# A change to a kernel

A Trainium2 kernel in Tile. Each change is traced through the code before it is run; then its result is given, and at the end why.

## The inputs

From the reference program:

~~~python
D_MODEL = 2048
BATCH = 1
SEQ = 256
DEPTH = 1
MLSTM_HEADS = 8
MLSTM_QK_DIM = 128
MLSTM_V_DIM = 256
MLSTM_QK_WIDTH = MLSTM_HEADS * MLSTM_QK_DIM
MLSTM_V_WIDTH = MLSTM_HEADS * MLSTM_V_DIM
CHUNK = 64
CONV_WIDTH = D_MODEL
CONV_GROUPS = 16
CONV_K = 3
EPS = 1e-6
SPLIT_WIDTHS = (
    MLSTM_QK_WIDTH, MLSTM_QK_WIDTH,
    MLSTM_V_WIDTH, MLSTM_V_WIDTH, MLSTM_V_WIDTH,
    MLSTM_HEADS, MLSTM_HEADS,
    CONV_WIDTH, CONV_WIDTH, CONV_WIDTH, CONV_WIDTH,
    D_MODEL, D_MODEL,
)
IN_WIDTH = sum(SPLIT_WIDTHS)
kernel_name = "hybrid_mlstm_shortconv_gated_block"
_drawn_inputs = setup_inputs
def setup_inputs(seed: int = 0) -> dict:
    key = jax.random.key(seed)
    ks = jax.random.split(key, 16)
    d = D_MODEL
    nrm = jax.random.normal
    x = nrm(ks[0], (BATCH, SEQ, d), jnp.float32)
    c = nrm(ks[1], (BATCH, d), jnp.float32)
    norm1_w = 1.0 + 0.05 * nrm(ks[2], (DEPTH, d), jnp.float32)
    w_ada = 0.3 * d ** -0.5 * nrm(ks[3], (DEPTH, d, 3 * d), jnp.float32)
    b_ada = 0.02 * nrm(ks[4], (DEPTH, 3 * d), jnp.float32)
    w_in = d ** -0.5 * nrm(ks[5], (DEPTH, d, IN_WIDTH), jnp.float32)
    b_in = 0.02 * nrm(ks[6], (DEPTH, IN_WIDTH), jnp.float32)
    offs = _split_offsets()
    f_off = offs[6]
    b_in = b_in.at[:, f_off:f_off + MLSTM_HEADS].add(jnp.linspace(3.0, 6.0, MLSTM_HEADS, dtype=jnp.float32))
    conv_w = CONV_K ** -0.5 * nrm(ks[7], (DEPTH, CONV_K, CONV_WIDTH), jnp.float32)
    headnorm_w = 1.0 + 0.05 * nrm(ks[8], (DEPTH, MLSTM_V_WIDTH), jnp.float32)
    w_proj_a = MLSTM_V_WIDTH ** -0.5 * nrm(ks[9], (DEPTH, MLSTM_V_WIDTH, d), jnp.float32)
    w_proj_b = CONV_WIDTH ** -0.5 * nrm(ks[10], (DEPTH, CONV_WIDTH, d), jnp.float32)
    w_out = d ** -0.5 * nrm(ks[11], (DEPTH, d, d), jnp.float32)
    normf_w = 1.0 + 0.05 * nrm(ks[12], (d,), jnp.float32)
    return {"x": x, "c": c, "norm1_w": norm1_w, "w_ada": w_ada, "b_ada": b_ada,
            "w_in": w_in, "b_in": b_in, "conv_w": conv_w, "headnorm_w": headnorm_w,
            "w_proj_a": w_proj_a, "w_proj_b": w_proj_b, "w_out": w_out, "normf_w": normf_w}
def setup_inputs(seed=0):
    import zlib
    import numpy as np
    out = dict(_drawn_inputs(seed))
    spreads = {}
    factors = {'norm1_w': 5.51, 'b_ada': 4.959, 'headnorm_w': 200.0}
    for name, (base, spread) in spreads.items():
        noise = np.random.default_rng([zlib.crc32(name.encode()), seed]).standard_normal(out[name].shape)
        drawn = base * np.exp(spread * noise) if base else spread * noise
        out[name] = __import__('jax').numpy.asarray(drawn.astype(out[name].dtype))
    for name, factor in factors.items():
        out[name] = (out[name] * factor).astype(out[name].dtype)
    return out
~~~

## The kernel

This version passes the check below.

~~~python
from collections import deque
from contextlib import ExitStack
import concourse.bass as bass
import concourse.tile as tile
from concourse import mybir
from concourse._compat import with_exitstack
F32 = mybir.dt.float32
F32R = mybir.dt.float32r
AF = mybir.ActivationFunctionType
ALU = mybir.AluOpType
PSUM = bass.MemoryType.PSUM
S, D, NH, DK, DV = 256, 2048, 8, 128, 256
EPS = 1e-6
OFF = {"qk": 0, "v": 2048, "o": 4096, "z": 6144, "if": 8192, "u": 8208, "B": 10256, "C": 12304,
       "zb": 14352, "gA": 16400, "gB": 18448}
COLS = ["n1", "b_shift", "b_scale", "b_gate", "qk", "gA", "gB", "u", "B", "C", "zb", "cw0", "cw1", "cw2"]
COL = {n: 16 * i for i, n in enumerate(COLS)}
NCOL = 16 * len(COLS) + 1
ROWS = ["c", "v", "o", "z", "hn", "nf"]
SEGMENTS = [("qk", 0, 2), ("v", 0, 4), ("o", 0, 6), ("z", 0, 9), ("gA", 0, 16),
            ("qk", 2, 16), ("v", 4, 16), ("o", 6, 16), ("z", 9, 16)]
FEATURE = ("qk", "gA")
KEEP = 4
def units():
    for grp, k0, k1 in SEGMENTS:
        for k in range(k0, k1):
            for half in range(2):
                yield ("outer", grp, k, half)
    for i in range(2):
        yield ("if", "if", i, 0)
    for j in range(4):
        for i in range(8):
            yield ("inner", "gB", j, i)
    for j in range(4):
        for grp in ("u", "C", "B", "zb"):
            for i in range(8):
                yield ("inner", grp, j, i)
    for j in range(4):
        for grp in ("yA", "yB"):
            for i in range(8):
                yield ("inner", grp, j, i)
    for k in range(16):
        for half in range(2):
            yield ("out", "out", k, half)
UNITS = list(units())
@with_exitstack
def body(ctx: ExitStack, tc: tile.TileContext, wu, wa, xT_d, x_d, cols_d, rows_d, out_d):
    nc = tc.nc
    act, dve, pool, pe, sync = nc.scalar, nc.vector, nc.gpsimd, nc.tensor, nc.sync
    slots = ctx.enter_context(tc.tile_pool(name="slots", bufs=1))
    wp = ctx.enter_context(tc.tile_pool(name="wp", bufs=1))
    ps = ctx.enter_context(tc.tile_pool(name="ps", bufs=2, space=PSUM))
    ctx.enter_context(tc.manual_schedule())
    RAW, AB, HL, HD = 6, 4, 3, 2
    def slot(tag, shape, name, dt=F32):
        return slots.tile(shape, dt, name=name, tag=tag)
    def psum(tag, name):
        return ps.tile([128, 2, 512], F32, name=name, tag=tag)
    def bcast_row(name, lo=0, n=D):
        return bass.AP(tensor=rows_d.tensor, offset=rows_d.offset + ROWS.index(name) * D + lo, ap=[[0, 128], [1, n]])
    cols = slot("cols", [128, NCOL], "cols")
    ident = slot("ident", [128, 128], "ident")
    ones = slot("ones", [128, 128], "ones")
    eps_c = slot("eps", [128, 1], "eps_c")
    dummy = slot("dummy", [128, 1], "dummy")
    def col(name, i, n=1):
        return cols[:, COL[name] + i:COL[name] + i + n]
    c_b = slot("cb", [128, D], "c_b")
    xT = slot("s2", [128, 16, S], "xT")
    sync.dma_start(c_b, bcast_row("c"))
    sync.dma_start(cols, cols_d)
    for i in range(4):
        sync.dma_start(xT[:, 4 * i:4 * i + 4, :], xT_d[:, 4 * i:4 * i + 4, :])
    dve.memset(ones, 1.0)
    dve.memset(eps_c, EPS)
    dve.memset(dummy, 1.0)
    pool.affine_select(ident, ones, pattern=[[-1, 128]], compare_op=ALU.is_equal, fill=0.0, base=0,
                       channel_multiplier=1)
    NU = len(UNITS)
    pieces = [(part, k, half) for k in range(16) for part in (1, 0) for half in range(2)]
    pieces += [(2, k, half) for k in range(16) for half in range(2)]
    stream = []
    nxt = 0
    due = 4.0
    for u in range(NU):
        while nxt < len(pieces) and nxt < due:
            stream.append(("a", nxt))
            nxt += 1
        stream.append(("w", u))
        due += 1.6 if u < 2 else 0.86
    raw, head, rest, ada = {}, {}, {}, {}
    state = {"issued": 0, "done": 0, "w": 0, "a": 0}
    def issue():
        while state["issued"] < len(stream):
            what, n = stream[state["issued"]]
            if what == "w":
                if n >= state["w"] + RAW:
                    return
                raw[n] = wp.tile([128, 1024], F32, name=f"raw{n}", tag="raw", bufs=RAW)
                sync.dma_start(raw[n], wu[n])
            else:
                if n >= state["a"] + AB:
                    return
                ada[n] = wp.tile([128, 1024], F32, name=f"ada{n}", tag="ada", bufs=AB)
                part, k, half = pieces[n]
                sync.dma_start(ada[n], wa[part, k, half])
            state["issued"] += 1
    issue()
    act.activation(c_b, c_b, AF.Silu)
    act.activation(dummy, dummy, AF.Sqrt)
    ssq = psum("g", "ssq")
    for k in range(16):
        sq = wp.tile([128, S], F32, name=f"sq{k}", tag="t1k", bufs=3)
        act.activation(sq, xT[:, k, :], AF.Square)
        pe.matmul(ssq[:, 0, :S], lhsT=ones, rhs=sq, start=(k == 0), stop=(k == 15))
    rstd_b = slot("rstd", [128, S], "rstd_b")
    act.activation(rstd_b, ssq[:, 0, :S], AF.Sqrt, bias=eps_c, scale=1.0 / D)
    dve.reciprocal(rstd_b, rstd_b)
    for k in range(16):
        pool.tensor_tensor(xT[:, k, :], xT[:, k, :], rstd_b, op=ALU.mult)
    bs1 = slot("bs1", [128, 16], "bs1")
    dve.tensor_scalar(bs1, cols[:, COL["b_scale"]:COL["b_scale"] + 16], 1.0, None, op0=ALU.add)
    hH = slot("s0", [128, 16, S], "hH", F32R)
    hL = slot("s1", [128, 16, S], "hL", F32R)
    acc = slot("acc", [128, 3, 16, 2], "acc")
    ab = slot("ab", [128, 2, 16], "ab")
    gate = slot("gate", [128, 16], "gate")
    def ada_piece(n):
        part, k, half = pieces[n]
        t = ada.pop(n)
        dve.scalar_tensor_tensor(t, t, 1.0, c_b[:, half * 1024:half * 1024 + 1024], op0=ALU.mult, op1=ALU.mult,
                                 accum_out=acc[:, part, k, half:half + 1])
        if part == 0 and half == 1:
            a, b = ab[:, 0, k:k + 1], ab[:, 1, k:k + 1]
            dve.scalar_tensor_tensor(a, acc[:, 1, k, 0:1], bs1[:, k:k + 1], acc[:, 1, k, 1:2], op0=ALU.add, op1=ALU.add)
            dve.tensor_tensor(a, a, col("n1", k), op=ALU.mult)
            dve.scalar_tensor_tensor(b, acc[:, 0, k, 0:1], col("b_shift", k), acc[:, 0, k, 1:2], op0=ALU.add, op1=ALU.add)
            act.activation(hH[:, k, :], xT[:, k, :], AF.Identity, bias=b, scale=a)
            hk = wp.tile([128, S], F32, name=f"h{k}", tag="t1k", bufs=3)
            act.activation(hk, xT[:, k, :], AF.Identity, bias=b, scale=a)
            dve.tensor_tensor(hL[:, k, :], hk, hH[:, k, :].bitcast(F32), op=ALU.subtract)
        if n == len(pieces) - 1:
            dve.tensor_tensor(gate, acc[:, 2, :, 0], acc[:, 2, :, 1], op=ALU.add)
            dve.tensor_tensor(gate, gate, cols[:, COL["b_gate"]:COL["b_gate"] + 16], op=ALU.add)
    keepH, keepL = {}, {}
    def split(n):
        kind, grp, k, half = UNITS[n]
        if kind == "out" and k >= 16 - KEEP:
            i = (k - (16 - KEEP)) * 2 + half
            h, l = keepH[i], keepL[i]
        else:
            h = wp.tile([128, 1024], F32R, name=f"wh{n}", tag="wh", bufs=HL)
            l = wp.tile([128, 1024], F32R, name=f"wl{n}", tag="wl", bufs=HL)
        r = raw.pop(n)
        act.activation(h, r, AF.Copy)
        dve.tensor_tensor(l, r, h.bitcast(F32), op=ALU.subtract)
        head[n], rest[n] = h, l
    def advance(upto):
        while state["done"] < len(stream):
            what, n = stream[state["done"]]
            if what == "w":
                if n > upto:
                    return
                split(n)
                state["w"] = n + 1
            else:
                ada_piece(n)
                state["a"] = n + 1
            state["done"] += 1
            issue()
    def mm_feature(tiles, w, j, sH, sL, k, first, last):
        wH, wL = w
        nb = 4 * len(tiles)
        for b in range(nb):
            o = tiles[b // 4].rearrange("p a (b n) -> p (a b) n", b=2)[:, b % 4, :]
            c = slice(j + 128 * b, j + 128 * b + 128)
            pe.matmul(o, lhsT=wH[:, c], rhs=sH[:, k, :], start=first and b % 2 == 0, stop=False, skip_group_check=True)
            pe.matmul(o, lhsT=wH[:, c], rhs=sL[:, k, :], start=False, stop=False, skip_group_check=True)
            pe.matmul(o, lhsT=wL[:, c], rhs=sH[:, k, :], start=False, stop=last and b % 2 == 1, skip_group_check=True)
    def mm_token(o, w, c0, aH, aL, k, t, first, last, banks=(0, 1)):
        wH, wL = w
        ts = slice(128 * t, 128 * t + 128)
        for a, ww, st, en in ((aH, wH, first, False), (aH, wL, False, False), (aL, wH, False, last)):
            for b in banks:
                pe.matmul(o[:, b, :], lhsT=a[:, k, ts], rhs=ww[:, c0 + 512 * b:c0 + 512 * b + 512], start=st, stop=en,
                          skip_group_check=True)
    fillers = deque()
    def run_fillers(n):
        for _ in range(min(n, len(fillers))):
            fillers.popleft()()
    dest = {}
    visits = {}
    def outer_begin(grp):
        if grp not in dest:
            tag = {"qk": "s3", "v": "s4", "o": "s5", "z": "s6", "gA": "s7"}[grp]
            if grp == "v":
                dest[grp] = slot(tag, [128, 2, NH, DV + 1], "v_ext")
                dve.memset(dest[grp][:, :, :, DV:DV + 1], 1.0)
            elif grp in FEATURE:
                dest[grp] = slot(tag, [128, 16, S], grp)
            else:
                dest[grp] = slot(tag, [128, 2, D], grp)
        visits[grp] = visits.get(grp, 0) + 1
    def outer_evac(grp, half, tiles):
        d = dest[grp]
        for i, p in enumerate(tiles):
            if grp in FEATURE:
                b0 = half * 8 + 4 * i
                pv = p.rearrange("p a (b n) -> p (a b) n", b=2)
                if visits[grp] == 1:
                    for b in range(4):
                        act.activation(d[:, b0 + b, :], pv[:, b, :], AF.Identity, bias=col(grp, b0 + b))
                else:
                    dve.tensor_tensor(d[:, b0:b0 + 4, :], pv, d[:, b0:b0 + 4, :], op=ALU.add)
            else:
                if grp == "v":
                    dd = d[:, i, 4 * half:4 * half + 4, :DV]
                    pv = p.rearrange("p a (b n) -> p (a b) n", b=2)
                else:
                    dd = d[:, i, half * 1024:half * 1024 + 1024]
                    pv = p.rearrange("p a n -> p (a n)")
                if visits[grp] == 1:
                    act.activation(dd, pv, AF.Copy)
                else:
                    dve.tensor_tensor(dd, pv, dd, op=ALU.add)
    def add_bias(grp):
        d = dest[grp]
        for half in range(2):
            bc = slot("bc", [128, 1024], f"bias_{grp}{half}")
            sync.dma_start(bc, bcast_row(grp, half * 1024, 1024))
            for i in range(2):
                if grp == "v":
                    dd = d[:, i, 4 * half:4 * half + 4, :DV]
                    bb = bc.rearrange("p (h n) -> p h n", h=4)
                else:
                    dd, bb = d[:, i, half * 1024:half * 1024 + 1024], bc
                pool.tensor_tensor(dd, dd, bb, op=ALU.add)
    def activate(d, func):
        def part(i):
            return lambda: act.activation(d[:, i], d[:, i], func)
        return [part(i) for i in range(d.shape[1])]
    def outer_after(grp, last_visit):
        if not last_visit:
            if grp not in FEATURE:
                add_bias(grp)
            return
        d = dest[grp]
        if grp == "o":
            dv = d.rearrange("p t (a n) -> p (t a) n", a=2)
            fillers.extend(activate(dv, AF.Sigmoid))
        elif grp == "gA":
            dv = d.rearrange("p (a b) n -> p a (b n)", b=4)
            fillers.extend(activate(dv, AF.Sigmoid))
        elif grp == "z":
            dv = d.rearrange("p t (a n) -> p (t a) n", a=2)
            fillers.extend(activate(dv, AF.Silu))
            def headnorm(half):
                def go():
                    bc = slot("bc", [128, 1024], f"hn{half}")
                    sync.dma_start(bc, bcast_row("hn", half * 1024, 1024))
                    for i in range(2):
                        dd = d[:, i, half * 1024:half * 1024 + 1024]
                        pool.tensor_tensor(dd, dd, bc, op=ALU.mult)
                return go
            fillers.extend([headnorm(0), headnorm(1)])
    ml = {}
    def gates_rows(pif):
        R = slot("cb", [NH, 8, S], "gate_rows")
        ml["R"] = R
        act.activation(R[:, 0, :], pif[0:NH, 0, :S], AF.Identity, bias=cols[0:NH, NCOL - 1:NCOL])
        act.activation(R[:, 1, :], pif[32:32 + NH, 0, :S], AF.Identity, bias=cols[32:32 + NH, NCOL - 1:NCOL])
    def gates_math():
        R = ml["R"]
        r = [R[:, i, :] for i in range(8)]
        def one():
            dve.tensor_scalar(r[2], r[1], -1.0, None, op0=ALU.mult)
            dve.tensor_tensor(r[3], r[1], r[2], op=ALU.max)
            act.activation(r[3], r[3], AF.Exp, scale=-1.0)
        def two():
            dve.tensor_scalar(r[4], r[3], 1.0, None, op0=ALU.add)
            act.activation(r[5], r[4], AF.Ln)
            dve.tensor_scalar(r[6], r[4], -1.0, None, op0=ALU.add)
            dve.tensor_tensor(r[6], r[3], r[6], op=ALU.subtract)
            dve.reciprocal(r[7], r[4])
        def three():
            dve.tensor_tensor(r[6], r[6], r[7], op=ALU.mult)
            dve.tensor_tensor(r[5], r[5], r[6], op=ALU.add)
            dve.scalar_tensor_tensor(r[1], r[1], 0.0, r[5], op0=ALU.min, op1=ALU.subtract)
            dve.memset(r[2], 0.0)
            dve.tensor_tensor_scan(r[3], r[1], r[2], 0.0, op0=ALU.add, op1=ALU.add)
        def four():
            dve.tensor_tensor(r[0], r[0], r[3], op=ALU.subtract)
            dve.tensor_tensor_scan(r[4], r[0], r[0], 0.0, op0=ALU.max, op1=ALU.max)
            dve.tensor_scalar(r[5], r[4], -1.0, None, op0=ALU.mult)
            dve.scalar_tensor_tensor(r[6], r[3], -1.0, r[4], op0=ALU.mult, op1=ALU.subtract)
        return [one, two, three, four]
    def gates_cols():
        R = ml["R"]
        pt = psum("a", "gates_t")
        for t in range(2):
            ts = slice(128 * t, 128 * t + 128)
            pe.transpose(pt[:, 0, t * 8:t * 8 + 8], R[:, 0, ts], ident[0:NH, 0:NH])
            pe.transpose(pt[:, 0, 16 + t * 8:24 + t * 8], R[:, 6, ts], ident[0:NH, 0:NH])
        gc = slot("gcols", [128, 2, 2, NH], "gcols")
        ml["a"], ml["enm"] = gc[:, 0], gc[:, 1]
        act.activation(gc[:, 0].rearrange("p t h -> p (t h)"), pt[:, 0, 0:16], AF.Copy)
        act.activation(gc[:, 1].rearrange("p t h -> p (t h)"), pt[:, 0, 16:32], AF.Exp)
        ml["ss"] = slot("ss", [128, 2, NH], "ss")
    def stage_a(h):
        qk = dest["qk"]
        p = psum("a", f"sc{h}")
        q, k = qk[:, h, :], qk[:, NH + h, :]
        pe.matmul(p[:, 0, 0:256], lhsT=k[:, 0:128], rhs=q, start=True, stop=False, skip_group_check=True)
        pe.matmul(p[:, 0, 256:384], lhsT=k[:, 128:256], rhs=q[:, 128:256], start=False, stop=True, skip_group_check=True)
        pe.matmul(p[:, 1, 0:256], lhsT=ident[0:NH, h:h + 1].to_broadcast([NH, 128]), rhs=ml["R"][:, 5, :],
                  start=True, stop=True)
        ml["p", h] = p
    def stage_b(h):
        p = ml.pop(("p", h))
        d = wp.tile([128, 3, 128], F32, name=f"d{h}", tag="dmat", bufs=3)
        df = d.rearrange("p a n -> p (a n)")
        for lo, hi, t in ((0, 256, 0), (256, 384, 1)):
            dve.tensor_scalar(df[:, lo:hi], p[:, 1, 128 * t:256], ml["a"][:, t, h:h + 1], 0.0, op0=ALU.add, op1=ALU.min)
        act.activation(df, df, AF.Exp)
        pool.affine_select(d[:, 0:3:2, :], d[:, 0:3:2, :], pattern=[[0, 2], [1, 128]], compare_op=ALU.is_ge,
                           fill=0.0, base=0, channel_multiplier=-1)
        dve.scalar_tensor_tensor(df, p[:, 0, 0:384], DK ** -0.5, df, op0=ALU.mult, op1=ALU.mult)
        ml["d", h] = d
    def stage_c(h):
        d = ml.pop(("d", h))
        v = dest["v"]
        p = psum("a", f"num{h}")
        n = DV + 1
        pe.matmul(p[:, 0, :n], lhsT=d[:, 0, :], rhs=v[:, 0, h, :], start=True, stop=True)
        pe.matmul(p[:, 1, :n], lhsT=d[:, 1, :], rhs=v[:, 0, h, :], start=True, stop=False)
        pe.matmul(p[:, 1, :n], lhsT=d[:, 2, :], rhs=v[:, 1, h, :], start=False, stop=True)
        ml["n", h] = p
    def stage_d(h):
        p = ml.pop(("n", h))
        o = dest["o"]
        dn = wp.tile([128, 2, 1], F32, name=f"dn{h}", tag="dn", bufs=2)
        den = p[:, :, DV:DV + 1]
        act.activation(dn, den, AF.Abs)
        dve.tensor_tensor(dn, dn, ml["enm"][:, :, h:h + 1], op=ALU.max)
        dve.reciprocal(dn, dn)
        for t in range(2):
            ov = o[:, t, h * DV:h * DV + DV]
            dve.scalar_tensor_tensor(ov, p[:, t, :DV], dn[:, t, :], ov, op0=ALU.mult, op1=ALU.mult)
            junk = wp.tile([128, S], F32, name=f"junk{h}{t}", tag="t1k", bufs=3)
            act.activation(junk, ov, AF.Square, accum_out=ml["ss"][:, t, h:h + 1])
    def stage_e():
        ss = ml["ss"]
        act.activation(ss, ss, AF.Sqrt, bias=eps_c, scale=1.0 / DV)
        dve.reciprocal(ss, ss)
    def stage_y(h):
        o, z, ss = dest["o"], dest["z"], ml["ss"]
        for t in range(2):
            c = slice(h * DV, h * DV + DV)
            dve.scalar_tensor_tensor(o[:, t, c], o[:, t, c], ss[:, t, h:h + 1], z[:, t, c], op0=ALU.mult, op1=ALU.mult)
    def stage_t(i):
        o = dest["o"]
        if i == 0:
            ml["haH"] = slot("s3", [128, 16, S], "haH", F32R)
            ml["haL"] = slot("s4", [128, 16, S], "haL", F32R)
        p = psum("a", f"yt{i}")
        pv = p.rearrange("p a (b n) -> p (a b) n", b=2)
        for b in range(4):
            for t in range(2):
                kb = 4 * i + b
                pe.transpose(pv[:, b, 128 * t:128 * t + 128], o[:, t, 128 * kb:128 * kb + 128], ident)
        hh, ll = ml["haH"][:, 4 * i:4 * i + 4, :], ml["haL"][:, 4 * i:4 * i + 4, :]
        act.activation(hh, pv, AF.Copy)
        dve.tensor_tensor(ll, pv, hh.bitcast(F32), op=ALU.subtract)
        if i == 3:
            ml["x"] = slot("s5", [128, 2, D], "x_res")
            sync.dma_start(ml["x"], x_d.rearrange("(t p) d -> p t d", p=128))
    def queue_mlstm():
        n = NH
        fillers.extend(gates_math())
        fillers.append(gates_cols)
        for i in range(n + 3):
            def step(i=i):
                if 0 <= i - 3 < n:
                    stage_d(i - 3)
                if 0 <= i - 2 < n:
                    stage_c(i - 2)
                if 0 <= i - 1 < n:
                    stage_b(i - 1)
                if i < n:
                    stage_a(i)
            fillers.append(step)
        fillers.append(stage_e)
        for h in range(NH):
            fillers.append(lambda h=h: stage_y(h))
        for i in range(4):
            fillers.append(lambda i=i: stage_t(i))
    hb = {}
    def operands(grp):
        if grp == "yA":
            return ml["haH"], ml["haL"]
        if grp == "yB":
            return hb["H"], hb["L"]
        return hH, hL
    def inner_evac(grp, j, p):
        pv = p.rearrange("p a (b n) -> p (a b) n", b=2)
        blocks = [4 * j + b for b in range(4)]
        js = slice(4 * j, 4 * j + 4)
        if grp == "gB":
            g = wp.tile([128, 4, S], F32, name=f"gB{j}", tag="ada", bufs=AB)
            hb["g", j] = g
            for b in range(4):
                act.activation(g[:, b, :], pv[:, b, :], AF.Identity, bias=col("gB", blocks[b]))
        elif grp == "u":
            if j == 0:
                hb["cv"] = slot("cb", [128, 2, 4, S], "conv_tmp")
            u = hb["cv"][:, 0]
            for b in range(4):
                act.activation(u[:, b, :], pv[:, b, :], AF.Identity, bias=col("u", blocks[b]))
        elif grp == "C":
            cu = slot("bc", [128, 4, S + 2], f"cu{j}")
            u, y = hb["cv"][:, 0], hb["cv"][:, 1]
            pool.memset(cu[:, :, 0:2], 0.0)
            for b in range(4):
                dve.scalar_tensor_tensor(cu[:, b, 2:], pv[:, b, :], col("C", blocks[b]), u[:, b, :],
                                         op0=ALU.add, op1=ALU.mult)
            def conv(b):
                def go():
                    dve.tensor_scalar(y[:, b, :], cu[:, b, 0:S], col("cw0", blocks[b]), None, op0=ALU.mult)
                    dve.scalar_tensor_tensor(y[:, b, :], cu[:, b, 1:S + 1], col("cw1", blocks[b]), y[:, b, :],
                                             op0=ALU.mult, op1=ALU.add)
                    dve.scalar_tensor_tensor(y[:, b, :], cu[:, b, 2:S + 2], col("cw2", blocks[b]), y[:, b, :],
                                             op0=ALU.mult, op1=ALU.add)
                return go
            fillers.extend([conv(b) for b in range(4)])
        elif grp == "B":
            y = hb["cv"][:, 1]
            for b in range(4):
                dve.scalar_tensor_tensor(y[:, b, :], pv[:, b, :], col("B", blocks[b]), y[:, b, :],
                                         op0=ALU.add, op1=ALU.mult)
        elif grp == "zb":
            sz, y = hb["cv"][:, 0], hb["cv"][:, 1]
            for b in range(4):
                act.activation(sz[:, b, :], pv[:, b, :], AF.Silu, bias=col("zb", blocks[b]))
            if j == 0:
                hb["H"] = slot("s2", [128, 16, S], "hbH", F32R)
                hb["L"] = slot("s6", [128, 16, S], "hbL", F32R)
            def one():
                dve.tensor_tensor(y, y, sz, op=ALU.mult)
            def two():
                act.activation(hb["H"][:, js, :], y, AF.Copy)
                dve.tensor_tensor(hb["L"][:, js, :], y, hb["H"][:, js, :].bitcast(F32), op=ALU.subtract)
            fillers.extend([one, two])
        elif grp == "yA":
            g = dest["gA"][:, js, :]
            dve.tensor_tensor(g, pv, g, op=ALU.mult)
        elif grp == "yB":
            g = hb["g", j]
            dve.tensor_tensor(g, pv, g, op=ALU.mult)
            if j == 0:
                hb["mH"] = slot("s0", [128, 16, S], "mH", F32R)
                hb["mL"] = slot("s1", [128, 16, S], "mL", F32R)
            a = dest["gA"][:, js, :]
            dve.tensor_tensor(g, g, a, op=ALU.add)
            act.activation(hb["mH"][:, js, :], g, AF.Copy)
            dve.tensor_tensor(hb["mL"][:, js, :], g, hb["mH"][:, js, :].bitcast(F32), op=ALU.subtract)
    fin = {}
    def out_prepare():
        for i, tag in enumerate(("s2", "s6")):
            t = slot(tag, [128, 4, 1024], f"keepH{i}", F32R)
            for b in range(4):
                keepH[4 * i + b] = t[:, b, :]
        for i, tag in enumerate(("s3", "s4")):
            t = slot(tag, [128, 4, 1024], f"keepL{i}", F32R)
            for b in range(4):
                keepL[4 * i + b] = t[:, b, :]
    def gate_broadcast(i):
        def go():
            if i == 0:
                fin["gate_b"] = slot("cb", [128, D], "gate_b")
            p = psum("a", f"gate{i}")
            pf = p.rearrange("p a n -> p (a n)")
            for b in range(8):
                dg = wp.tile([128, 128], F32, name=f"dg{i}{b}", tag="dg", bufs=4)
                dve.tensor_scalar(dg, ident, gate[:, 8 * i + b:8 * i + b + 1], None, op0=ALU.mult)
                pe.matmul(pf[:, 128 * b:128 * b + 128], lhsT=ones, rhs=dg, start=(b % 4 == 0), stop=(b % 4 == 3),
                          skip_group_check=True)
            act.activation(fin["gate_b"][:, 1024 * i:1024 * i + 1024], pf, AF.Copy)
        return go
    def norm_weights():
        for i in range(2):
            fin["nf", i] = wp.tile([128, 1024], F32, name=f"nf{i}", tag="ada", bufs=AB)
            sync.dma_start(fin["nf", i], bcast_row("nf", 1024 * i, 1024))
    def out_evac(t, c, p):
        if "r" not in fin:
            fin["r"] = slot("s7", [128, 2, D], "r")
            fin["ss"] = slot("fss", [128, 2, 4], "fss")
            fin["tot"] = slot("tot", [128, 2, 1], "tot")
        cs = slice(512 * c, 512 * c + 512)
        r, x = fin["r"][:, t, cs], ml["x"][:, t, cs]
        dve.tensor_tensor(r, p, fin["gate_b"][:, cs], op=ALU.mult)
        dve.tensor_tensor(r, r, x, op=ALU.add)
        act.activation(x, r, AF.Square, accum_out=fin["ss"][:, t, c:c + 1])
        pool.tensor_tensor(r, r, fin["nf", c // 2][:, 512 * (c % 2):512 * (c % 2) + 512], op=ALU.mult)
        if c == 3:
            tot = fin["tot"][:, t, :]
            dve.tensor_reduce(tot, fin["ss"][:, t, :], axis=mybir.AxisListType.X, op=ALU.add)
            act.activation(tot, tot, AF.Sqrt, bias=eps_c, scale=1.0 / D)
            dve.reciprocal(tot, tot)
            for cc in range(4):
                ccs = slice(512 * cc, 512 * cc + 512)
                if cc % 2 == 0:
                    dve.tensor_scalar(fin["r"][:, t, ccs], fin["r"][:, t, ccs], tot, None, op0=ALU.mult)
                else:
                    act.activation(fin["r"][:, t, ccs], fin["r"][:, t, ccs], AF.Copy, scale=tot)
                sync.dma_start(out_d[128 * t:128 * t + 128, ccs], fin["r"][:, t, ccs])
    cur = {}
    n_visits = {}
    for g, _, _ in SEGMENTS:
        n_visits[g] = n_visits.get(g, 0) + 1
    for n, (kind, grp, k, half) in enumerate(UNITS):
        if kind == "out" and k == 0 and half == 0:
            run_fillers(len(fillers))
            norm_weights()
        if kind == "out" and n + HD >= NU - 2 * KEEP and not keepH:
            out_prepare()
        advance(n + HD)
        if kind == "outer":
            seg = next(s for s in SEGMENTS if s[0] == grp and s[1] <= k < s[2])
            first, last = k == seg[1], k == seg[2] - 1
            if first:
                if half == 0:
                    outer_begin(grp)
                tag = "ga"[half]
                cur[half] = [psum(tag, f"{grp}{k}{half}{i}") for i in range(2)]
            w = (head.pop(n), rest.pop(n))
            if grp in FEATURE:
                mm_feature(cur[half], w, 0, hH, hL, k, first, last)
            else:
                for t in range(2):
                    mm_token(cur[half][t], w, 0, hH, hL, k, t, first, last)
            if last:
                outer_evac(grp, half, cur[half])
                if half == 1:
                    outer_after(grp, visits[grp] == n_visits[grp])
            run_fillers(1)
        elif kind == "if":
            w = (head.pop(n), rest.pop(n))
            if k == 0:
                cur["if"] = psum("g", "if")
            o = cur["if"][:, 0, :S]
            for b in range(8):
                kk = 8 * k + b
                c = slice(128 * b, 128 * b + 128)
                pe.matmul(o, lhsT=w[0][:, c], rhs=hH[:, kk, :], start=(kk == 0), stop=False)
                pe.matmul(o, lhsT=w[0][:, c], rhs=hL[:, kk, :], start=False, stop=False)
                pe.matmul(o, lhsT=w[1][:, c], rhs=hH[:, kk, :], start=False, stop=(kk == 15))
            if k == 1:
                gates_rows(cur["if"])
                queue_mlstm()
        elif kind == "inner":
            if half == 0:
                cur["g"] = psum("g", f"{grp}{k}")
            w = (head.pop(n), rest.pop(n))
            sH, sL = operands(grp)
            mm_feature([cur["g"]], w, 0, sH, sL, 2 * half, half == 0, False)
            mm_feature([cur["g"]], w, 512, sH, sL, 2 * half + 1, False, half == 7)
            if half == 7:
                inner_evac(grp, k, cur["g"])
                if grp == "gB" and k == 3:
                    for j in range(4):
                        gv = hb["g", j].rearrange("p a n -> p (a n)")
                        fillers.append(lambda gv=gv: act.activation(gv, gv, AF.Sigmoid))
                if grp == "yA" and k == 2:
                    fillers.extend([gate_broadcast(0), gate_broadcast(1)])
            run_fillers(1)
        else:
            if k == 0:
                for t in range(2):
                    cur[t, half] = psum("ga"[t], f"out{t}{half}")
            w = (head[n], rest[n])
            kept = k >= 16 - KEEP
            mm_token(cur[0, half], w, 0, hb["mH"], hb["mL"], k, 0, k == 0, k == 15)
            if kept:
                if k == 15:
                    for b in range(2):
                        out_evac(0, 2 * half + b, cur[0, half][:, b, :])
            else:
                mm_token(cur[1, half], w, 0, hb["mH"], hb["mL"], k, 1, k == 0, False)
                head.pop(n)
                rest.pop(n)
    for c in range(4):
        half, b = divmod(c, 2)
        for k in range(16 - KEEP, 16):
            n = NU - 2 * (16 - k) + half
            mm_token(cur[1, half], (head[n], rest[n]), 0, hb["mH"], hb["mL"], k, 1, False, k == 15, banks=(b,))
        out_evac(1, c, cur[1, half][:, b, :])
def kernel(**inputs):
    import numpy as np
    import concourse.bacc as _bacc
    import concourse.tile as _tile
    from concourse.bass_utils import run_bass_kernel_spmd as _run
    a = {k: np.asarray(v) for k, v in inputs.items()}
    w_in, wpa, wpb, w_out = a["w_in"][0], a["w_proj_a"][0], a["w_proj_b"][0], a["w_out"][0]
    b_in = a["b_in"][0]
    w_if = np.zeros((D, 128), w_in.dtype)
    w_if[:, 0:NH] = w_in[:, OFF["if"]:OFF["if"] + NH]
    w_if[:, 32:32 + NH] = w_in[:, OFF["if"] + NH:OFF["if"] + 2 * NH]
    def unit(kind, grp, k, half):
        if kind == "outer":
            c = OFF[grp] + 1024 * half
            return w_in[128 * k:128 * k + 128, c:c + 1024]
        if kind == "out":
            return w_out[128 * k:128 * k + 128, 1024 * half:1024 * half + 1024]
        if kind == "if":
            return w_if[1024 * k:1024 * k + 1024].reshape(8, 128, 128).transpose(1, 0, 2).reshape(128, 1024)
        src, c = {"yA": (wpa, 0), "yB": (wpb, 0)}.get(grp, (w_in, OFF.get(grp)))
        blk = src[256 * half:256 * half + 256, c + 512 * k:c + 512 * k + 512]
        return blk.reshape(2, 128, 512).transpose(1, 0, 2).reshape(128, 1024)
    wu = np.stack([unit(*u) for u in UNITS])
    wa = np.ascontiguousarray(a["w_ada"][0].T).reshape(3, 16, 128, 2, 1024).transpose(0, 1, 3, 2, 4)
    x = a["x"][0]
    xT = np.ascontiguousarray(x.T).reshape(16, 128, S).transpose(1, 0, 2)
    def c16(v):
        return v.reshape(-1, 128).T
    b_ada = a["b_ada"][0]
    parts = {"n1": a["norm1_w"][0], "b_shift": b_ada[0:D], "b_scale": b_ada[D:2 * D], "b_gate": b_ada[2 * D:],
             "cw0": a["conv_w"][0, 0], "cw1": a["conv_w"][0, 1], "cw2": a["conv_w"][0, 2]}
    bif = np.zeros((128, 1), b_in.dtype)
    bif[0:NH, 0] = b_in[OFF["if"]:OFF["if"] + NH]
    bif[32:32 + NH, 0] = b_in[OFF["if"] + NH:OFF["if"] + 2 * NH]
    cols = np.concatenate([c16(parts[n] if n in parts else b_in[OFF[n]:OFF[n] + D]) for n in COLS] + [bif], axis=1)
    rows = np.stack([a["c"][0], b_in[OFF["v"]:OFF["v"] + D], b_in[OFF["o"]:OFF["o"] + D],
                     b_in[OFF["z"]:OFF["z"] + D], a["headnorm_w"][0], a["normf_w"]])
    arrays = {"wu": wu, "wa": wa, "xT": xT, "x": x, "cols": cols, "rows": rows}
    arrays = {k: np.ascontiguousarray(v) for k, v in arrays.items()}
    nc = _bacc.Bacc("TRN2", target_bir_lowering=False, num_devices=1, dynamic_dma_scratch_size=1024)
    aps = [nc.dram_tensor(k, v.shape, mybir.dt.from_np(v.dtype), kind="ExternalInput").ap() for k, v in arrays.items()]
    aps.append(nc.dram_tensor("out", (S, D), F32, kind="ExternalOutput").ap())
    with _tile.TileContext(nc) as tc:
        body(tc, *aps)
    r = _run(nc, [arrays], core_ids=[0])
    return r.results[0]["out"].reshape(1, S, D)
~~~

## The check

Each version is built for the chip and then run in the instruction-level simulator with its race detector on. The run must end, and the outputs must be finite and agree with the reference within bounds. A version can fail by a data race, a semaphore race, a deadlock, NaN or inf, wrong values, a read of memory that it has not written, or a refusal by the build. The simulator fills memory that was never written with NaN and refuses most reads of bytes that still belong to an earlier tile. Tile gives a tile its slot at its first write; tiles of one tag take their slots in the order in which the code first writes them, while other ready work may be reordered; a deadlock over slots is found when the kernel is built.

## Change 1, to the kernel above

~~~diff
--- before.py
+++ after.py
@@ -17,10 +17,12 @@
 COL = {n: 16 * i for i, n in enumerate(COLS)}
 NCOL = 16 * len(COLS) + 1
 ROWS = ["c", "v", "o", "z", "hn", "nf"]
-SEGMENTS = [("qk", 0, 2), ("v", 0, 4), ("o", 0, 6), ("z", 0, 9), ("gA", 0, 16),
-            ("qk", 2, 16), ("v", 4, 16), ("o", 6, 16), ("z", 9, 16)]
+SEGMENTS = [("qk", 0, 7), ("v", 0, 3), ("o", 0, 4), ("z", 0, 6), ("gA", 0, 11),
+            ("qk", 7, 16), ("v", 3, 16), ("o", 4, 16), ("z", 6, 16), ("gA", 11, 16)]
+ADA = (2.5, 0.74, 0.4)
 FEATURE = ("qk", "gA")
 KEEP = 4
+WARM = (14, 0, 4, 12)
 def units():
     for grp, k0, k1 in SEGMENTS:
         for k in range(k0, k1):
@@ -67,10 +69,12 @@
         return cols[:, COL[name] + i:COL[name] + i + n]
     c_b = slot("cb", [128, D], "c_b")
     xT = slot("s2", [128, 16, S], "xT")
-    sync.dma_start(c_b, bcast_row("c"))
-    sync.dma_start(cols, cols_d)
+    c_row = slot("s3", [128, D], "c_row")
+    pool.memset(c_row, 0.0)
+    act.dma_start(c_row[0:1, :], rows_d[ROWS.index("c"):ROWS.index("c") + 1, :])
     for i in range(4):
         sync.dma_start(xT[:, 4 * i:4 * i + 4, :], xT_d[:, 4 * i:4 * i + 4, :])
+    sync.dma_start(cols, cols_d)
     dve.memset(ones, 1.0)
     dve.memset(eps_c, EPS)
     dve.memset(dummy, 1.0)
@@ -80,14 +84,16 @@
     pieces = [(part, k, half) for k in range(16) for part in (1, 0) for half in range(2)]
     pieces += [(2, k, half) for k in range(16) for half in range(2)]
     stream = []
+    at = [0.0] * 4
+    for n in range(4, len(pieces)):
+        at.append(ADA[0] if n == 4 else at[-1] + 1.0 / ADA[1 if pieces[n][0] < 2 else 2])
     nxt = 0
-    due = 4.0
     for u in range(NU):
-        while nxt < len(pieces) and nxt < due:
+        need = 4 * (UNITS[u][2] + 1) if UNITS[u][0] == "outer" else 64
+        while nxt < len(pieces) and (at[nxt] <= u or nxt < need):
             stream.append(("a", nxt))
             nxt += 1
         stream.append(("w", u))
-        due += 1.6 if u < 2 else 0.86
     raw, head, rest, ada = {}, {}, {}, {}
     state = {"issued": 0, "done": 0, "w": 0, "a": 0}
     def issue():
@@ -106,18 +112,47 @@
                 sync.dma_start(ada[n], wa[part, k, half])
             state["issued"] += 1
     issue()
-    act.activation(c_b, c_b, AF.Silu)
-    act.activation(dummy, dummy, AF.Sqrt)
-    ssq = psum("g", "ssq")
-    for k in range(16):
-        sq = wp.tile([128, S], F32, name=f"sq{k}", tag="t1k", bufs=3)
-        act.activation(sq, xT[:, k, :], AF.Square)
-        pe.matmul(ssq[:, 0, :S], lhsT=ones, rhs=sq, start=(k == 0), stop=(k == 15))
+    act.activation(dummy, dummy, AF.Silu)
+    warm = psum("a", "warm")
+    def keep_warm(n):
+        for _ in range(n):
+            pe.matmul(warm[:, 0, 0:128], lhsT=ones, rhs=ones, start=True, stop=True)
+    keep_warm(WARM[0])
+    cps = []
+    for i in range(2):
+        cp = psum("g", f"c{i}")
+        cps.append(cp)
+        for b in range(2):
+            lo = 1024 * i + 512 * b
+            pe.matmul(cp[:, b, :], lhsT=ones, rhs=c_row[:, lo:lo + 512], start=True, stop=True)
+    keep_warm(WARM[1])
+    ssq = psum("a", "ssq")
+    sqs = []
+    def silu_c(j):
+        act.activation(c_b[:, 1024 * j:1024 * j + 1024], cps[j].rearrange("p a n -> p (a n)"), AF.Silu)
+    for i in range(4):
+        sq = slot(f"s{4 + i}", [128, 4, S], f"sq{i}")
+        sqs.append(sq)
+        act.activation(sq, xT[:, 4 * i:4 * i + 4, :], AF.Square)
+        if i == 2:
+            silu_c(0)
+        if i % 2 == 1:
+            pool.tensor_tensor(sq, sq, sqs[i - 1], op=ALU.add)
+            for b in range(4):
+                pe.matmul(ssq[:, 0, 0:S], lhsT=ones, rhs=sq[:, b, :], start=(i == 1 and b == 0), stop=(i == 3 and b == 3))
+            keep_warm(WARM[2] if i == 1 else 0)
+    silu_c(1)
+    act.activation(dummy, ones[:, 0:1], AF.Sqrt)
+    std_b = slot("std", [128, S], "std_b")
     rstd_b = slot("rstd", [128, S], "rstd_b")
-    act.activation(rstd_b, ssq[:, 0, :S], AF.Sqrt, bias=eps_c, scale=1.0 / D)
-    dve.reciprocal(rstd_b, rstd_b)
-    for k in range(16):
-        pool.tensor_tensor(xT[:, k, :], xT[:, k, :], rstd_b, op=ALU.mult)
+    act.activation(std_b, ssq[:, 0, 0:S], AF.Sqrt, bias=eps_c, scale=1.0 / D)
+    act.activation(dummy, warm[:, 0, 0:1], AF.Copy)
+    keep_warm(WARM[3])
+    def x_norm():
+        dve.reciprocal(rstd_b, std_b)
+        dve.tensor_tensor(xT[:, 0, :], xT[:, 0, :], rstd_b, op=ALU.mult)
+        for i in range(1, 16):
+            pool.tensor_tensor(xT[:, i, :], xT[:, i, :], rstd_b, op=ALU.mult)
     bs1 = slot("bs1", [128, 16], "bs1")
     dve.tensor_scalar(bs1, cols[:, COL["b_scale"]:COL["b_scale"] + 16], 1.0, None, op0=ALU.add)
     hH = slot("s0", [128, 16, S], "hH", F32R)
@@ -131,6 +166,8 @@
         dve.scalar_tensor_tensor(t, t, 1.0, c_b[:, half * 1024:half * 1024 + 1024], op0=ALU.mult, op1=ALU.mult,
                                  accum_out=acc[:, part, k, half:half + 1])
         if part == 0 and half == 1:
+            if k == 0:
+                x_norm()
             a, b = ab[:, 0, k:k + 1], ab[:, 1, k:k + 1]
             dve.scalar_tensor_tensor(a, acc[:, 1, k, 0:1], bs1[:, k:k + 1], acc[:, 1, k, 1:2], op0=ALU.add, op1=ALU.add)
             dve.tensor_tensor(a, a, col("n1", k), op=ALU.mult)
@@ -138,23 +175,29 @@
             act.activation(hH[:, k, :], xT[:, k, :], AF.Identity, bias=b, scale=a)
             hk = wp.tile([128, S], F32, name=f"h{k}", tag="t1k", bufs=3)
             act.activation(hk, xT[:, k, :], AF.Identity, bias=b, scale=a)
+            if k == 0:
+                split_head(0)
             dve.tensor_tensor(hL[:, k, :], hk, hH[:, k, :].bitcast(F32), op=ALU.subtract)
         if n == len(pieces) - 1:
             dve.tensor_tensor(gate, acc[:, 2, :, 0], acc[:, 2, :, 1], op=ALU.add)
             dve.tensor_tensor(gate, gate, cols[:, COL["b_gate"]:COL["b_gate"] + 16], op=ALU.add)
     keepH, keepL = {}, {}
+    def split_head(n):
+        head[n] = wp.tile([128, 1024], F32R, name=f"wh{n}", tag="wh", bufs=HL)
+        dve.tensor_copy(head[n], raw[n])
     def split(n):
         kind, grp, k, half = UNITS[n]
         if kind == "out" and k >= 16 - KEEP:
             i = (k - (16 - KEEP)) * 2 + half
-            h, l = keepH[i], keepL[i]
+            head[n], rest[n] = keepH[i], keepL[i]
         else:
-            h = wp.tile([128, 1024], F32R, name=f"wh{n}", tag="wh", bufs=HL)
-            l = wp.tile([128, 1024], F32R, name=f"wl{n}", tag="wl", bufs=HL)
+            if n:
+                head[n] = wp.tile([128, 1024], F32R, name=f"wh{n}", tag="wh", bufs=HL)
+            rest[n] = wp.tile([128, 1024], F32R, name=f"wl{n}", tag="wl", bufs=HL)
         r = raw.pop(n)
-        act.activation(h, r, AF.Copy)
-        dve.tensor_tensor(l, r, h.bitcast(F32), op=ALU.subtract)
-        head[n], rest[n] = h, l
+        if n:
+            act.activation(head[n], r, AF.Copy)
+        dve.tensor_tensor(rest[n], r, head[n].bitcast(F32), op=ALU.subtract)
     def advance(upto):
         while state["done"] < len(stream):
             what, n = stream[state["done"]]
@@ -171,12 +214,12 @@
     def mm_feature(tiles, w, j, sH, sL, k, first, last):
         wH, wL = w
         nb = 4 * len(tiles)
-        for b in range(nb):
-            o = tiles[b // 4].rearrange("p a (b n) -> p (a b) n", b=2)[:, b % 4, :]
-            c = slice(j + 128 * b, j + 128 * b + 128)
-            pe.matmul(o, lhsT=wH[:, c], rhs=sH[:, k, :], start=first and b % 2 == 0, stop=False, skip_group_check=True)
-            pe.matmul(o, lhsT=wH[:, c], rhs=sL[:, k, :], start=False, stop=False, skip_group_check=True)
-            pe.matmul(o, lhsT=wL[:, c], rhs=sH[:, k, :], start=False, stop=last and b % 2 == 1, skip_group_check=True)
+        passes = ((wH, sH, first, False), (wH, sL, False, False), (wL, sH, False, last))
+        for w, h, st, en in passes:
+            for b in range(nb):
+                o = tiles[b // 4].rearrange("p a (b n) -> p (a b) n", b=2)[:, b % 4, :]
+                pe.matmul(o, lhsT=w[:, j + 128 * b:j + 128 * b + 128], rhs=h[:, k, :], start=st and b % 2 == 0,
+                          stop=en and b % 2 == 1, skip_group_check=True)
     def mm_token(o, w, c0, aH, aL, k, t, first, last, banks=(0, 1)):
         wH, wL = w
         ts = slice(128 * t, 128 * t + 128)
@@ -185,6 +228,7 @@
                 pe.matmul(o[:, b, :], lhsT=a[:, k, ts], rhs=ww[:, c0 + 512 * b:c0 + 512 * b + 512], start=st, stop=en,
                           skip_group_check=True)
     fillers = deque()
+    zw_fillers = []
     def run_fillers(n):
         for _ in range(min(n, len(fillers))):
             fillers.popleft()()
@@ -223,46 +267,48 @@
                     act.activation(dd, pv, AF.Copy)
                 else:
                     dve.tensor_tensor(dd, pv, dd, op=ALU.add)
-    def add_bias(grp):
+    def row_op(grp, row, op):
         d = dest[grp]
-        for half in range(2):
-            bc = slot("bc", [128, 1024], f"bias_{grp}{half}")
-            sync.dma_start(bc, bcast_row(grp, half * 1024, 1024))
-            for i in range(2):
+        bcs = []
+        def load():
+            for half in range(2):
+                bc = wp.tile([128, 1024], F32, name=f"{row}_{half}", tag="bc", bufs=2)
+                sync.dma_start(bc, bcast_row(row, half * 1024, 1024))
+                bcs.append(bc)
+        def part(half, i):
+            def go():
                 if grp == "v":
-                    dd = d[:, i, 4 * half:4 * half + 4, :DV]
-                    bb = bc.rearrange("p (h n) -> p h n", h=4)
+                    dd, bb = d[:, i, 4 * half:4 * half + 4, :DV], bcs[half].rearrange("p (h n) -> p h n", h=4)
                 else:
-                    dd, bb = d[:, i, half * 1024:half * 1024 + 1024], bc
-                pool.tensor_tensor(dd, dd, bb, op=ALU.add)
+                    dd, bb = d[:, i, half * 1024:half * 1024 + 1024], bcs[half]
+                dve.tensor_tensor(dd, dd, bb, op=op)
+            return go
+        return load, [part(half, i) for half in range(2) for i in range(2)]
     def activate(d, func):
         def part(i):
             return lambda: act.activation(d[:, i], d[:, i], func)
         return [part(i) for i in range(d.shape[1])]
+    def idle():
+        pass
     def outer_after(grp, last_visit):
         if not last_visit:
-            if grp not in FEATURE:
-                add_bias(grp)
             return
         d = dest[grp]
+        if grp == "gA":
+            fillers.extend(activate(d.rearrange("p (a b) n -> p a (b n)", b=4), AF.Sigmoid))
+            return
+        if grp == "qk":
+            return
+        load, parts = row_op(grp, grp, ALU.add)
+        load()
+        fillers.extend([idle] * 3 + parts)
         if grp == "o":
-            dv = d.rearrange("p t (a n) -> p (t a) n", a=2)
-            fillers.extend(activate(dv, AF.Sigmoid))
-        elif grp == "gA":
-            dv = d.rearrange("p (a b) n -> p a (b n)", b=4)
-            fillers.extend(activate(dv, AF.Sigmoid))
+            fillers.extend(activate(d.rearrange("p t (a n) -> p (t a) n", a=2), AF.Sigmoid))
         elif grp == "z":
-            dv = d.rearrange("p t (a n) -> p (t a) n", a=2)
-            fillers.extend(activate(dv, AF.Silu))
-            def headnorm(half):
-                def go():
-                    bc = slot("bc", [128, 1024], f"hn{half}")
-                    sync.dma_start(bc, bcast_row("hn", half * 1024, 1024))
-                    for i in range(2):
-                        dd = d[:, i, half * 1024:half * 1024 + 1024]
-                        pool.tensor_tensor(dd, dd, bc, op=ALU.mult)
-                return go
-            fillers.extend([headnorm(0), headnorm(1)])
+            fillers.extend(activate(d.rearrange("p t (a n) -> p (t a) n", a=2), AF.Silu))
+            load, parts = row_op("z", "hn", ALU.mult)
+            fillers.append(load)
+            zw_fillers.extend(parts)
     ml = {}
     def gates_rows(pif):
         R = slot("cb", [NH, 8, S], "gate_rows")
@@ -377,6 +423,7 @@
     def queue_mlstm():
         n = NH
         fillers.extend(gates_math())
+        fillers.extend(zw_fillers)
         fillers.append(gates_cols)
         for i in range(n + 3):
             def step(i=i):
@@ -417,7 +464,7 @@
             for b in range(4):
                 act.activation(u[:, b, :], pv[:, b, :], AF.Identity, bias=col("u", blocks[b]))
         elif grp == "C":
-            cu = slot("bc", [128, 4, S + 2], f"cu{j}")
+            cu = wp.tile([128, 4, S + 2], F32, name=f"cu{j}", tag="bc", bufs=2)
             u, y = hb["cv"][:, 0], hb["cv"][:, 1]
             pool.memset(cu[:, :, 0:2], 0.0)
             for b in range(4):
@@ -460,9 +507,16 @@
                 hb["mH"] = slot("s0", [128, 16, S], "mH", F32R)
                 hb["mL"] = slot("s1", [128, 16, S], "mL", F32R)
             a = dest["gA"][:, js, :]
-            dve.tensor_tensor(g, g, a, op=ALU.add)
-            act.activation(hb["mH"][:, js, :], g, AF.Copy)
-            dve.tensor_tensor(hb["mL"][:, js, :], g, hb["mH"][:, js, :].bitcast(F32), op=ALU.subtract)
+            def merge():
+                dve.tensor_tensor(g, g, a, op=ALU.add)
+            def merge_split():
+                act.activation(hb["mH"][:, js, :], g, AF.Copy)
+                dve.tensor_tensor(hb["mL"][:, js, :], g, hb["mH"][:, js, :].bitcast(F32), op=ALU.subtract)
+            if j < 3:
+                fillers.extend([merge, merge_split])
+            else:
+                merge()
+                merge_split()
     fin = {}
     def out_prepare():
         for i, tag in enumerate(("s2", "s6")):
@@ -501,18 +555,18 @@
         dve.tensor_tensor(r, r, x, op=ALU.add)
         act.activation(x, r, AF.Square, accum_out=fin["ss"][:, t, c:c + 1])
         pool.tensor_tensor(r, r, fin["nf", c // 2][:, 512 * (c % 2):512 * (c % 2) + 512], op=ALU.mult)
-        if c == 3:
-            tot = fin["tot"][:, t, :]
-            dve.tensor_reduce(tot, fin["ss"][:, t, :], axis=mybir.AxisListType.X, op=ALU.add)
-            act.activation(tot, tot, AF.Sqrt, bias=eps_c, scale=1.0 / D)
-            dve.reciprocal(tot, tot)
-            for cc in range(4):
-                ccs = slice(512 * cc, 512 * cc + 512)
-                if cc % 2 == 0:
-                    dve.tensor_scalar(fin["r"][:, t, ccs], fin["r"][:, t, ccs], tot, None, op0=ALU.mult)
-                else:
-                    act.activation(fin["r"][:, t, ccs], fin["r"][:, t, ccs], AF.Copy, scale=tot)
-                sync.dma_start(out_d[128 * t:128 * t + 128, ccs], fin["r"][:, t, ccs])
+    def out_finish(t):
+        tot = fin["tot"][:, t, :]
+        dve.tensor_reduce(tot, fin["ss"][:, t, :], axis=mybir.AxisListType.X, op=ALU.add)
+        act.activation(tot, tot, AF.Sqrt, bias=eps_c, scale=1.0 / D)
+        dve.reciprocal(tot, tot)
+        for c in range(4):
+            cs = slice(512 * c, 512 * c + 512)
+            if c % 2 == 0:
+                dve.tensor_scalar(fin["r"][:, t, cs], fin["r"][:, t, cs], tot, None, op0=ALU.mult)
+            else:
+                act.activation(fin["r"][:, t, cs], fin["r"][:, t, cs], AF.Copy, scale=tot)
+            sync.dma_start(out_d[128 * t:128 * t + 128, cs], fin["r"][:, t, cs])
     cur = {}
     n_visits = {}
     for g, _, _ in SEGMENTS:
@@ -588,12 +642,15 @@
                 mm_token(cur[1, half], w, 0, hb["mH"], hb["mL"], k, 1, k == 0, False)
                 head.pop(n)
                 rest.pop(n)
-    for c in range(4):
+    for c in (0, 2, 1, 3):
         half, b = divmod(c, 2)
         for k in range(16 - KEEP, 16):
             n = NU - 2 * (16 - k) + half
             mm_token(cur[1, half], (head[n], rest[n]), 0, hb["mH"], hb["mL"], k, 1, False, k == 15, banks=(b,))
         out_evac(1, c, cur[1, half][:, b, :])
+        if c == 0:
+            out_finish(0)
+    out_finish(1)
 def kernel(**inputs):
     import numpy as np
     import concourse.bacc as _bacc
~~~

### Trace

1. The hunks, in order.
- Constants: `SEGMENTS` splits `qk` at 7, `v` at 3, `o` at 4, `z` at 6 and `gA` at 11 (two visits each); `ADA` and `WARM` are new.
- Prologue: `c_row` (tag `s3`) is zeroed and its row 0 loaded on the ACT queue; the `cols` load moves later.
- Stream: ada pieces are placed by `at` and `need`.
- Norm: `warm` and `ssq` use PSUM tag `a`, `c0` and `c1` use tag `g`, `sq0..3` use `s4..s7`, and `std` is new; `x_norm` is deferred.
- `split_head(0)` goes to DVE; `mm_feature` becomes pass-major.
- `row_op` replaces `add_bias`; tag `bc` moves to `wp` with two buffers; `zw_fillers` is new.
- The merge of `yB` becomes fillers for `j < 3`; `out_finish` is separated and the tail order becomes 0, 2, 1, 3.

2. `c_row`. `pool.memset(c_row, 0.0)` covers all 128 partitions, and the row DMA overwrites partition 0. With `lhsT=ones`, each output is the sum over partitions, that is `c` on every partition. Each 512-column output fills one bank. Could NaN enter from partitions 1 to 127? The memset closes that. `silu_c(0)` and `silu_c(1)` fill both halves of `c_b` before any ada piece reads it.

3. PSUM. Each tile spans two banks, so two tags of two buffers use all eight. Tag `a` holds `warm` then `ssq`; tag `g` holds `c0` then `c1`. Unit 0 takes two `g` tiles after both SiLUs, and unit 1 takes two `a` tiles after the Sqrt of `ssq` and the last warm matmuls. No later instruction names any of the four, so the slots can be released.

4. The `ssq` sum. At i=1, `sq1 += sq0` and four matmuls start the group; at i=3, `sq3 += sq2` and four end it. All 16 blocks count once. The warm matmuls between them carry `start=True`, which the Trainium skill's PSUM page says clears bits of its own bank only; `warm` owns another bank.

5. Deferred norm. `x_norm` runs at piece 3, (part 0, k 0, half 1), before `act.activation(hH[:, k, :], xT...)`. It writes `xT` block 0 on DVE and blocks 1 to 15 on Pool, each ahead of its reader in the code. `std_b` was written before the loop. GpSimd touches SBUF operands only here.

6. `split_head(0)` reads `raw[0]` before `split(0)`. Was it issued? The stream begins a0..a3, w0, w1, then a4..a7 (u=2 has k=1, so need is 8), then w2. The initial `issue()` sends a0..a3, w0, w1 and stops at a4, since 4 >= 0+4. So `raw[0]` exists. `split(0)` skips both the new tile and the ACT copy through `if n:`, and still computes `rest[0]`. DVE writing an F32R tile is already how `wl` is written, and the subtraction takes the copy's own bits.

7. Does a unit ever use `hH` blocks not yet formed? Unit u with block k has at least 4(k+1) pieces ahead of it: u=0 gives 4, u=13 (k=6) gives 28, and `gA` k=10 gives 44. `advance(n + HD)` processes those before unit n's matmuls. Issue also cannot stall: when piece n is next, `state["a"]` is n, which is above n-4.

8. The late pieces are the tight place: `c_b` gives tag `cb` to `gate_rows`. There are 160 outer units, so `gates_rows` comes at unit 161. at[63] = 2.5 + 59/0.74 = 82.23, and at[95] = 82.23 + 32/0.4 = 162.23. Piece 95 thus precedes w163. At unit 161 `advance(163)` runs first and consumes piece 95. So `c_b` is last read before `gate_rows` is written, by one unit. The `gB` tiles on tag `ada` come from unit 169.

9. Pass-major `mm_feature`. Pass one starts at b=0 and clears that bank; b=1 finds its bits clear and overwrites. b=2 starts the next bank. Passes two and three have no start and add. The old order gave the same sum. The loop rebinds `w` only after `wH, wL` were taken.

10. Second visits. `visits` of 1 evacuates with ACT and, for features, the bias; the second adds with DVE. Row biases now come once, after the last visit, before Sigmoid or SiLU in filler order. v needs 7 fillers and the next `o` segment has 24 units, so its two `bc` buffers are free when `o` calls `load()`. o needs 7 before the 20 units of `z`.

11. For `z`, the queue is 3 idle, 4 biases, 4 SiLU, then the `hn` load. z's last unit and ten `gA` units run 11 of these, leaving the load at the front; the sigmoids, gate math and headnorm products follow it. The products therefore find `bcs` filled and still precede `stage_y`.

12. `cu` also uses `bc`. From unit 162 the queue is 1+4+4+4+1+11+1+8+4 = 38, plus four `gB` sigmoids. C's first evacuation is at unit 209, after 47 filler calls, so the `hn` tiles are finished. The four convs run at 209 to 212, before B's evacuation at 217.

13. The yB merges. `g`, `a` and `js` belong to each call, so no closure is shared. j=2's pair has 16 units before j=3 ends, and `run_fillers(len(fillers))` empties the queue before `out`. `norm_weights` takes `ada` slots only after that.

14. Tail. For token half 0 all four columns of `fss` are written at k=15; `out_finish(0)` follows. For half 1, c=0,2,1,3 touch separate banks, and `out_finish(1)` follows all four. `x` and `r` columns do not overlap.

15. Space per partition, in bytes with 32-byte padding. Slots: s0..s7 131136, `cb` 8192, `cols` 928, `ident` and `ones` 1024, `rstd` and `std` 2048, small tiles 960; sum 144288. `wp`: raw 24576, ada 16384, t1k 3072, wh and wl 24576, dmat 4608, dn 64, dg 2048, bc 8256; sum 83584. Total 227872. Active space is 229376 by the Trainium skill's SBUF page; less the kernel's 1024 scratch, 228352 remains. It fits by 480 bytes; any further builder reserve is not shown.

16. Weighing: no reader was found ahead of its writer, and no slot cycle. The riskiest new access is the last read of `c_b` before `gate_rows`, closed by `advance(n + HD)` preceding the `if` branch. The narrow space margin is the main remaining doubt. The forecast is a pass.

Verdict before the run: it passes the check (chance of passing: 84 in 100).

### Result

The version passed the check.

## Why change 1 passed

A near version read memory that it had not written, or went out of bounds:

~~~text
RuntimeError: Attempt to read data for sbuf tensor hH_165 (id: 28) accessed memory that's uninitialized
~~~

From that version to this one:

~~~diff
--- before.py
+++ after.py
@@ -71,5 +71,5 @@
     xT = slot("s2", [128, 16, S], "xT")
     c_row = slot("s3", [128, D], "c_row")
-    dve.memset(c_row, 0.0)
+    pool.memset(c_row, 0.0)
     act.dma_start(c_row[0:1, :], rows_d[ROWS.index("c"):ROWS.index("c") + 1, :])
     for i in range(4):
@@ -90,5 +90,6 @@
     nxt = 0
     for u in range(NU):
-        while nxt < len(pieces) and at[nxt] <= u:
+        need = 4 * (UNITS[u][2] + 1) if UNITS[u][0] == "outer" else 64
+        while nxt < len(pieces) and (at[nxt] <= u or nxt < need):
             stream.append(("a", nxt))
             nxt += 1
~~~

The easiest place to break was the pacing of the ada pieces against the units. Each `hH[:, k, :]` is written only inside `ada_piece`, after the four pieces of block k. Tile orders a reader only behind writers that precede it in the code. So those pieces must be consumed by `advance(n + HD)` before the unit's matmuls are written.

In the near version the loop tested only `at[nxt] <= u`. Here `at[4]` is 2.5 and each of the next pieces adds 1/0.74, giving 3.85, 5.20 and 6.55 for pieces 5, 6 and 7. Unit 2 (`qk`, k=1) calls `advance(4)`, which reaches pieces 4 and 5 only. Piece 7 comes just before w7 and is consumed at unit 4, where `advance(6)` goes on past w6 until it meets w7. The matmuls of unit 2 therefore read `hH` block 1 unwritten. The message names `hH_165` but no reader, so unit 2 is the likely one.

`need = 4 * (UNITS[u][2] + 1)` closes this: u=2 forces pieces 4 to 7 ahead of w2. The earlier kernel was protected by `due`, which is 8.92 before w4, so pieces 0 to 8 came first. The `memset` line moved between engines does not touch `hH`. The rule is in the code and the check; a chip run of the near version is not run.

The trace in hindsight. Step 7 decided it: the counts 4, 28 and 44 hold, and it names the very order that the near version lacked. Step 8 says `c_b` is last read before `gate_rows` "by one unit"; that margin is right, but the call it names is not. Piece 95 is due at 162.23 and sits before w163, so `advance(162)` in unit 160 already consumes it after w162, one unit before the `if` branch of unit 161 writes `gate_rows`. The order still holds. Step 15 recounts to 227872 bytes and a margin of 480; its doubt about further builder reserve rested on an unshown size, and the result settles that the build fits. Step 16 ranked the `c_b` read above the `hH` pacing, although the near version broke at `hH`.

To carry over. When a change retimes the production of blocks by a rate, compute for the first few consumers which pieces have been consumed by then, and look for a line such as `need` that forces the producer first whatever the rate.
